# A change to a kernel

A Trainium2 kernel in Tile. Each change is traced through the code before it is run; then its result is given, and at the end why.

## The inputs

From the reference program:

~~~python
D_MODEL = 1024
BATCH = 1
SEQ = 512
DEPTH = 2
N_MIXERS = 4
DN_ALPHA = (2.0 * DEPTH) ** 0.25
DN_BETA = (8.0 * DEPTH) ** -0.25
LN_EPS = 1e-5
GDN_HEADS = 8
GDN_DK = D_MODEL // GDN_HEADS
GDN_DV = D_MODEL // GDN_HEADS
GDN_CONV = 4
GDN_CHUNK = 64
RET_HEADS = 4
RET_DK = D_MODEL // RET_HEADS
RET_DV = 2 * D_MODEL // RET_HEADS
RET_CHUNK = 128
RET_ROPE_BASE = 10000.0
GMLP_CHUNK = 128
GMLP_WIDTH = 2 * D_MODEL
GMLP_GROUPS = 8
SB_HEADS = 16
SB_DH = D_MODEL // SB_HEADS
SB_BLOCK = 128
FFN_HIDDEN = ((8 * D_MODEL // 3 + 255) // 256) * 256
FFN_CONV = 3
F32 = jnp.float32
DEPTH_2 = 1
HG_HEADS = 4
HG_HD = 128
HG_WIDTH = HG_HEADS * HG_HD
HG_CHUNK = 64
NSA_HEADS = 8
NSA_KV_HEADS = 2
NSA_HD = 64
NSA_GROUP = NSA_HEADS // NSA_KV_HEADS
NSA_WIDTH = NSA_HEADS * NSA_HD
NSA_KV_WIDTH = NSA_KV_HEADS * NSA_HD
N_BRANCH = 3
CMP_BLOCK = 32
CMP_STRIDE = 16
CMP_HIDDEN = 256
SLC_BLOCK = 64
SLC_TOPK = 16
SLC_Q_CHUNK = 64
WIN = 512
WIN_Q_BLOCK = 128
ROPE_DIM = NSA_HD // 4
def setup_inputs(seed=0):
    out = dict(first_inputs(seed))
    for name, value in second_inputs(seed + 1).items():
        if name != "x":
            out[name + "_2"] = value
    return out
def setup_inputs(seed=0):
    import zlib
    import numpy as np
    out = dict(_drawn_inputs(seed))
    spreads = {}
    factors = {'cond_b': 8.0,
     'ada_b': 4.429,
     'ffn_conv_b': 8.0,
     'gdn_norm_w': 8.0,
     'norm1_g_2': 6.833,
     'hg_norm_g_2': 22.073,
     'q_norm_g_2': 93.804,
     'k_norm_g_2': 30.593,
     'pe_cmp_2': 200.0,
     'norm2_g_2': 20.198,
     'conv_b_2': 20.775}
    for name, (base, spread) in spreads.items():
        noise = np.random.default_rng([zlib.crc32(name.encode()), seed]).standard_normal(out[name].shape)
        drawn = base * np.exp(spread * noise) if base else spread * noise
        out[name] = __import__('jax').numpy.asarray(drawn.astype(out[name].dtype))
    for name, factor in factors.items():
        out[name] = (out[name] * factor).astype(out[name].dtype)
    return out
~~~

## The kernel

This version passes the check below. Parts that the changes do not touch are left out, as marked.

~~~python
import math
from contextlib import ExitStack
from itertools import chain
import numpy as np
import concourse.bass as bass
import concourse.tile as tile
from concourse import mybir
from concourse._compat import with_exitstack
import concourse._compat as _compat
def _warn_once_fixed(msg, *args, **kwargs):
    kwargs.pop("level", None)
_compat.warn_once_per_call_stack = _warn_once_fixed
# ... lines 13 to 22 left out
OP = mybir.AluOpType
# ... lines 24 to 26 left out
T = 512
# ... lines 28 to 104 left out
def kernel_body(ctx: ExitStack, tc: tile.TileContext, a, out: bass.AP, stop=99):
# ... lines 106 to 120 left out
    V, A, G, PE = [Engine(e) for e in (nc.vector, nc.scalar, nc.gpsimd, nc.tensor)]
    def nosync(later, earlier):
        tc.add_manual_dep(later.ins, earlier.ins.name,
                          mybir.DependencyInfo(mybir.DependencyClass.NoSync, mybir.DependencyReason.DATA), reason="order")
    cpool = ctx.enter_context(tc.tile_pool(name="cpool", bufs=1))
    wpool = ctx.enter_context(tc.tile_pool(name="wpool", bufs=1))
    apool = ctx.enter_context(tc.tile_pool(name="apool", bufs=1))
    tpool = ctx.enter_context(tc.tile_pool(name="tpool", bufs=1))
    psum = ctx.enter_context(tc.tile_pool(name="psum", bufs=1, space=PSUM))
# ... lines 130 to 132 left out
    def act(o, i, func, **kw):
        name = SETS.get(func)
        if name is None:
            return A.activation(o, i, func, **kw)
        if table[0] != name:
            load = A.preload_act_table_set(name)
            for u in table[2]:
                nosync(load, u)
            table[:3] = [name, load, []]
        r = A.activation(o, i, func, **kw)
        nosync(r, table[1])
        table[2].append(r)
        return r
    UK = 2
# ... lines 147 to 160 left out
        return psum.tile([P, T], F32, name=name, tag="mm", bufs=4)
    def psp(name="ps"):
        return psum.tile([P, T], F32, name=name, tag="ps", bufs=4)
# ... lines 164 to 187 left out
        maskr[mi] = cpool.tile([P, P], F32R, name="maskr%d" % mi)
        V.tensor_copy(maskr[mi], mk)
    ones = cpool.tile([P, P], F32, name="ones")
    V.memset(ones, 1.0)
    zero1 = cpool.tile([P, 1], F32, name="zero1")
    V.memset(zero1, 0.0)
    keep = cpool.tile([P, T], F32, name="keep")
    V.memset(keep, 1.0)
    V.memset(keep[:, 0:T:P], 0.0)
    def ccol(v, name):
        t_ = cpool.tile([P, 1], F32, name=name)
        V.memset(t_, v)
        return t_
    eps_l = ccol(1e-5 / (ALPHA * ALPHA), "eps_l")
    eps_r = ccol(1e-6, "eps_r")
    for half, src in ((0, vec), (1, vecb)):
        pv = psp("pv")
        for k in range(3):
            PE.transpose(pv[:, k * P:(k + 1) * P], src[:, k * P:(k + 1) * P], ident)
        V.tensor_copy(vecT[:, half * 384:half * 384 + 384], pv[:, :384])
    def col(name, k=0, n=1):
        o = VOFF[name] + k
        return vecT[:, o:o + n]
    ahead = {}
    def wload(src, k0, nk, c0):
        raw = wpool.tile([P, UK, 256], F32, name="wr", tag="wr", bufs=4)[:, :nk]
        SP.dma_start(raw, rows(src[k0 * P:(k0 + nk) * P, c0:c0 + 256]))
        return raw
    def wunit(src, k0, nk, c0):
        raw = ahead.pop((k0, c0)) if (k0, c0) in ahead else wload(src, k0, nk, c0)
        tick()
        return split_unit(raw, nk, 256)
    def split_unit(raw, nk, n):
        hi = wpool.tile([P, UK, 256], F32R, name="wh", tag="wh", bufs=3)[:, :nk, :n]
        lo = wpool.tile([P, UK, 256], F32R, name="wl", tag="wl", bufs=3)[:, :nk, :n]
        act(hi, raw, AF.Copy)
        V.tensor_sub(lo, raw, hi)
        return hi, lo
    def mm3(ps, w, h, first, last):
        PE.matmul(ps, w[0], h[0], start=first, stop=False)
        PE.matmul(ps, w[0], h[1], start=False, stop=False)
        pace[1] = PE.matmul(ps, w[1], h[0], start=False, stop=last)
    def skew(jobs):
        for t in range(max(len(j) + u for u, j in enumerate(jobs))):
            for u in range(len(jobs)):
                if 0 <= t - u < len(jobs[u]):
                    jobs[u][t - u]()
            yield
# ... lines 236 to 241 stand in the diff
        kt = len(hs) if feed is None else 8
        def products(k, cells):
            h = hs[k]
            if gn or not late_low:
                for ps, hi, lo in cells:
                    mm3(ps, (hi, lo), h, k == 0, k == kt - 1)
                return
            for ps, hi, lo in cells:
                PE.matmul(ps, hi, h[0], start=k == 0, stop=False)
                PE.matmul(ps, lo, h[0], start=False, stop=False)
            for ps, hi, lo in cells:
                pace[1] = PE.matmul(ps, hi, h[1], start=False, stop=k == kt - 1)
        for gn, grp in enumerate(groups):
            pss = []
            for g in grp:
                pss.append([(mmp if len(pss) < 2 else psp)() for _ in range(2)])
            held = []
            for k0 in range(0, kt, UK):
                nk = min(UK, kt - k0)
                if len(hs) <= k0:
                    feed(k0)
                us = [wunit(src, k0, nk, g[0]) for g in grp]
                if split_last and gn == len(groups) - 1 and k0 >= kt - 2 * UK:
                    held += [(k0 + k, us[0][0][:, k], us[0][1][:, k]) for k in range(nk)]
                    continue
# ... lines 267 to 277 stand in the diff
                continue
            for _ in skew([evac(g[1] * 2 + n, pss[gi][n]) or [] for gi, g in enumerate(grp) for n in range(2)]):
                pass
    def dense_tm(hs, src, c0, evac):
        kt = len(hs)
        ps = [psum.tile([P, T], F32, name="mmt", tag="mm", bufs=4)[:, :256] for _ in range(4)]
        for k0 in range(0, kt, UK):
            hi, lo = wunit(src, k0, UK, c0)
            for k in range(k0, k0 + UK):
                for i in range(4):
                    ts = slice(i * P, (i + 1) * P)
                    hh, hl = hs[k][0][:, ts], hs[k][1][:, ts]
                    PE.matmul(ps[i], hh, hi[:, k - k0], start=k == 0, stop=False)
                    PE.matmul(ps[i], hh, lo[:, k - k0], start=False, stop=False)
                    pace[1] = PE.matmul(ps[i], hl, hi[:, k - k0], start=False, stop=k == kt - 1)
        for i in range(4):
            evac(i, ps[i])
    def split(src, pool=None, names=("hh", "hl")):
        pool = pool or (at, at)
        hi, lo = pool[0](F32R, names[0]), pool[1](F32R, names[1])
        act(hi, src, AF.Copy)
        V.tensor_sub(lo, src, hi)
        return hi, lo
    def affine_split(src, ca, cb, first=False):
        hi, lo = at(F32R, "hh"), at(F32R, "hl")
        f = tt("hf")
        a_, v_ = (f, hi) if first else (hi, f)
        V.tensor_scalar(v_, src, ca, cb, op0=OP.mult, op1=OP.add)
        act(a_, src, AF.Identity, bias=cb, scale=ca)
        table[3] = V.tensor_sub(lo, f, hi)
        return hi, lo
    def rsqrt_newton(dst, y0, v, eps, tmp):
        V.scalar_tensor_tensor(tmp, y0, -0.5, y0, op0=OP.mult, op1=OP.mult)
        V.scalar_tensor_tensor(tmp, v, eps, tmp, op0=OP.add, op1=OP.mult)
        V.scalar_tensor_tensor(dst, tmp, 1.5, y0, op0=OP.add, op1=OP.mult)
    X = cpool.tile([P, 8, T], F32, name="X")
    ecol = cpool.tile([P, 8], F32, name="ecol")
    e2col = cpool.tile([P, 8], F32, name="e2col")
    act(e2col, col("c_2", 0, 8), AF.Silu)
    mod = [cpool.tile([P, 48], F32, name=f"mod{l}") for l in range(3)]
    def rows_to_cols(ps, nblk, dst, bias, nq=4):
        sb = tt("rowsb")
        act(sb[:, :nblk * P], ps[:, :nblk * P], AF.Copy)
        pt = psp("pt")
        for b in range(nblk):
            PE.transpose(pt[:, b * P:(b + 1) * P], sb[:, b * P:(b + 1) * P], ident)
        V.tensor_tensor(dst.rearrange("p (q b) -> p b q", b=nblk),
                        pt[:, :nblk * P].rearrange("p (b r) -> p b r", b=nblk)[:, :, 0:P:P // nq],
                        bias.rearrange("p (q b) -> p b q", b=nblk), op=OP.add)
    pc = psp("pc")
# ... lines 328 to 355 left out
    for i in range(4):
        for hf in range(2):
            xt_ = at(name="xin")
            SP.dma_start(xt_, a["x"][0, i * P:(i + 1) * P, hf * T:(hf + 1) * T])
            xin.append(xt_)
# ... lines 361 to 365 left out
    def first_mod(b):
        pa = psp("pa")
        acc = aws[b, 0]
        if b:
            nosync(V.tensor_scalar(acc, acc, ecol[:, 0:1], None, op0=OP.mult), table[3])
            for k in range(1, 8):
                V.scalar_tensor_tensor(acc, aws[b, k], ecol[:, k:k + 1], acc, op0=OP.mult, op1=OP.add)
        for k in range(1 if b else 8):
            for u in range(2):
                PE.matmul(pa[64 * u:64 * u + 64, :256],
                          ones[:, :64] if b else ecol[:, k:k + 1].to_broadcast([P, 64]),
# ... lines 377 to 379 left out
        act(sb[:, :256], pa[:, :256], AF.Copy)
        pt = psp("pt")
# ... lines 382 to 385 left out
        V.tensor_tensor(m3, pt[:, :256].rearrange("p (j r) -> p j r", j=2)[:, :, 0:P:64], b3_, op=OP.add)
# ... lines 387 to 392 left out
    def ada_jobs(w, e, m, bname, vecs):
        for v in vecs:
            for n in (2 * v, 2 * v + 1):
                acc = []
                for k0 in range(0, 8, 2):
                    jobs.append((w, e, m, bname, n, k0, acc))
    def ada_step():
        if jobs:
# ... lines 401 to 403 left out
            late.append((jobs.pop(0), aw))
        if len(late) > 1 or (late and not jobs):
            (w, e, m, bname, n, k0, acc), aw = late.pop(0)
            if k0 == 0:
                acc.append(wpool.tile([P, T], F32, name="adacc", tag="adacc", bufs=2))
                paced(V.tensor_scalar(acc[0], aw[:, 0], e[:, 0:1], None, op0=OP.mult))
            else:
                V.scalar_tensor_tensor(acc[0], aw[:, 0], e[:, k0:k0 + 1], acc[0], op0=OP.mult, op1=OP.add)
            V.scalar_tensor_tensor(acc[0], aw[:, 1], e[:, k0 + 1:k0 + 2], acc[0], op0=OP.mult, op1=OP.add)
            if k0 == 6:
                q, v = n % 2, n // 2
                if q == 0:
                    adps[0] = psp("pad")
                ps = adps[0]
                PE.matmul(ps[64 * q:64 * q + 64], ones[:, :64], acc[0], start=True, stop=True,
                          tile_position=(0, 64 * q))
                if q == 1:
                    rows_to_cols(ps, 4, m[:, v * 8:(v + 1) * 8], col(bname, v * 8, 8), 2)
    def tick():
        cnt[0] += 1
        if cnt[0] % pace[0] == 0:
            ada_step()
    def ada_finish():
        while jobs or late:
            ada_step()
    for k in range(8):
        px = mmp("px")
        for i in range(4):
            PE.transpose(px[:, i * P:(i + 1) * P], xin[2 * i + k // 4][:, (k % 4) * P:(k % 4 + 1) * P], ident)
        act(X[:, k], px, AF.Copy)
    def out_x():
        for i in range(4):
            for hf in range(2):
                po = psp("po")
                for k in range(4):
                    PE.transpose(po[:, k * P:(k + 1) * P], X[:, hf * 4 + k, i * P:(i + 1) * P], ident)
                ob = tt("ob")
                if hf:
                    V.tensor_copy(ob, po)
                else:
                    act(ob, po, AF.Copy)
                SP.dma_start(out[0, i * P:(i + 1) * P, hf * T:(hf + 1) * T], ob)
    def plus1(dst, src):
        V.tensor_scalar(dst, src, 1.0, None, op0=OP.add)
    def residual_norm(hs, src, gcol):
        s1, s2, m0 = tt("s1"), tt("s2"), tt("m0")
        st = {}
        def square(j):
# ... lines 452 to 457 stand in the diff
                G.tensor_tensor(s1, X[:, 0], X[:, 1], op=OP.add)
# ... lines 459 to 480 stand in the diff
                PE.matmul(p2, ones, square(j), start=False, stop=j == 7)
        dense_fm(hs, src, [[(g * 256, g)] for g in range(4)], evac, split_last=True)
        p1, p2 = st["p"]
        d2, dl = tt("d2"), tt("dl")
        act(d2, p1, AF.Square, scale=1.0 / D)
        act(dl, p1, AF.Copy, scale=1.0 / D)
        var = tt("var")
        V.scalar_tensor_tensor(var, p2, 1.0 / D, d2, op0=OP.mult, op1=OP.subtract)
        y0 = tt("y0")
        act(y0, var, AF.Ln, bias=eps_l)
        act(y0, y0, AF.Exp, scale=-0.5)
        for j in range(8):
            if j < 2:
                V.tensor_sub(X[:, j], X[:, j], dl)
            else:
                G.tensor_tensor(X[:, j], X[:, j], dl, op=OP.subtract)
        rsqrt_newton(y0, y0, var, eps_l, d2)
        return y0
    def gain_cols(l, s):
        g1 = sm("g1", 8)
        V.tensor_scalar(g1, mod[l][:, s * 8:s * 8 + 8], 1.0 / ALPHA, 1.0 / ALPHA, op0=OP.mult, op1=OP.add)
        return g1
    def after_norm(y0, l, which, ml, sc, sh):
        o = (2 * l + which) * 8
        g, b = col("ln_g", o, 8), col("ln_b", o, 8)
        res = []
        if ml is not None:
            ca, cb = sm("ca", 8), sm("cb", 8)
            V.scalar_tensor_tensor(ca, mod[ml][:, sc * 8:sc * 8 + 8], 1.0, g, op0=OP.add, op1=OP.mult)
            V.scalar_tensor_tensor(cb, mod[ml][:, sc * 8:sc * 8 + 8], 1.0, b, op0=OP.add, op1=OP.mult)
            V.tensor_add(cb, cb, mod[ml][:, sh * 8:sh * 8 + 8])
        for j in range(8):
            V.tensor_mul(X[:, j], X[:, j], y0)
            if ml is not None:
                res.append(affine_split(X[:, j], ca[:, j:j + 1], cb[:, j:j + 1], j == 0))
        for j in range(8):
            r = act(X[:, j], X[:, j], AF.Identity, bias=b[:, j:j + 1], scale=g[:, j:j + 1])
            if ml is not None:
                nosync(r, table[3])
        return res
    def conv(ps, dst, taps, bias=None):
        K = len(taps)
        if bias is None:
            act(dst, ps, AF.Identity, scale=taps[K - 1])
        else:
            act(dst, ps, AF.Identity, scale=taps[K - 1], bias=bias)
        for s in range(1, K):
            V.scalar_tensor_tensor(dst[:, s:], ps[:, :T - s], taps[K - 1 - s], dst[:, s:],
                                   op0=OP.mult, op1=OP.add)
    def ffn(l, hs):
        gate = {}
        hid, hidb = {}, {}
        def ev(tag, ps):
            j = tag % 64
            def g0():
                gate[j] = tt("fgate")
                conv(ps, gate[j], [col("ffn_conv_w", l * 66 + t_ * 22 + j) for t_ in range(3)],
                     col("ffn_conv_b", l * 22 + j))
            def u1():
                if 8 <= j < 14:
                    if j % 2 == 0:
                        hidb[0] = bt(F32R, "ulb")
                    hl = hidb[0][:, j % 2]
                else:
                    hl = (zt if j >= 14 else at)(F32R, "ul")
                hid[j] = split(gate[j], (at, lambda *_: hl), ("uh", "ul"))
            if tag < 64:
                return [g0, lambda: act(gate[j], gate[j], AF.Silu)]
            return [lambda: V.tensor_mul(gate[j], gate[j], ps), u1]
# ... lines 550 to 556 stand in the diff
        w = a["gdn_w_in"]
        kT, qT, zT, vt = {}, {}, {}, {}
        ssq = cpool.tile([P, 64], F32, name="ssq")
        def taps(j):
            return [col("gdn_conv_w", t_ * 24 + j) for t_ in range(4)]
        def transposed(src):
            pt = psp("ptr")
            for c in range(4):
                PE.transpose(pt[:, c * P:(c + 1) * P], src[:, c * P:(c + 1) * P], ident)
            return pt
        def ev(tag, ps):
            kind, h = tag // 16, tag % 16
            if kind == 3:
                zT[h] = zt(name="zT")
                return [lambda: act(zT[h], ps, AF.Silu)]
            st = {}
            def s0():
                st["a"] = tt("gacc")
                conv(ps, st["a"], taps((8, 0, 16)[kind] + h))
            def s1():
                acc = d = st["a"]
                if kind < 2:
                    d = at(name="kT" if kind == 0 else "qT")
                    (kT if kind == 0 else qT)[h] = d
                act(d, acc, AF.Silu)
                st["pt"] = transposed(d)
            def s2():
                pt = st["pt"]
                if kind == 2:
                    vt[h] = at(name="vt")
                    V.tensor_tensor(vt[h].rearrange("p (c d) -> p c d", c=4), pt.rearrange("p (c d) -> p c d", c=4),
                                    b3(beta[:, h * 4:h * 4 + 4], P), op=OP.mult)
                    return
                junk = tt("junk")
                for c in range(4):
                    o = kind * 32 + h * 4 + c
                    act(junk[:, c * P:(c + 1) * P], pt[:, c * P:(c + 1) * P], AF.Square, accum_out=ssq[:, o:o + 1])
            return [s0, s1, s2]
        dense_fm(hs, w, [[(1024, 0), (1280, 1), (1536, 2)], [(1792, 3)]], ev, feed)
        pab = mmp("pab")
        for k0 in range(0, 8, 4):
            abw = wpool.tile([P, UK, 256], F32, name="wr", tag="wr", bufs=4).rearrange(
                "p a b -> p (a b)").rearrange("p (k n) -> p k n", k=4)
            V.memset(abw, 0.0)
            SP.dma_start(abw[:, :, :16], rows(w[k0 * P:(k0 + 4) * P, 4096:4112]))
            hi, lo = split_unit(abw.rearrange("p k n -> p (k n)").rearrange("p (a b) -> p a b", a=2), 2, 256)
            hi, lo = [x.rearrange("p a b -> p (a b)").rearrange("p (k n) -> p k n", k=4) for x in (hi, lo)]
            for k in range(4):
# ... lines 605 to 612 left out
        act(u[:16], pab[:16], AF.Identity, bias=par[:16, 0:1], scale=misc[:16, 0:1])
# ... lines 614 to 616 left out
        V.scalar_tensor_tensor(sp[:16], u[:16], 0.0, e1[:16], op0=OP.max, op1=OP.add)
        V.tensor_scalar(sp[:16], sp[:16], par[:16, 2:3], None, op0=OP.mult)
        V.tensor_tensor_scan(u[:16], keep[:16], sp[:16], 0.0, op0=OP.mult, op1=OP.add)
        pab2 = psp("pab2")
# ... lines 621 to 633 left out
        pgl = psp("pgl")
# ... lines 635 to 660 left out
        prt = psp("prt")
# ... lines 662 to 667 left out
        def decayed(h, lhs, rhs, roff, dst):
            pk = psp("pk")
            pr = psp("pr")
# ... lines 671 to 685 left out
        for h in range(8):
# ... lines 687 to 689 left out
            for b in range(4):
# ... lines 691 to 693 left out
                else:
                    act(diag[bs, 4 * h:4 * h + 4, :], u3[bs, :, bs], AF.Copy)
# ... lines 696 to 710 left out
        dense_fm(hs, w, [[(g * 256, 8 + g)] for g in range(4)], ev)
        l2norm(32)
        V.tensor_scalar(rq, rq, P ** -0.5, None, op0=OP.mult)
        dense_fm(hs, w, [[(2048 + g * 256, 16 + g)] for g in range(4)], ev)
# ... lines 715 to 718 left out
        def four(f, lhs, rhs):
            pq = psp("pq")
# ... lines 721 to 724 left out
        def acopy(pq):
            o = tt("tb")
            act(o, pq, AF.Copy)
# ... lines 728 to 747 left out
        dense_fm(hs, w, [[(3072 + g * 256, 24 + g)] for g in range(4)], ev)
# ... lines 749 to 759 left out
        def gated_norm(c):
# ... lines 761 to 765 left out
            def n1():
                act(ro, r2, AF.Ln, bias=eps_r)
                act(ro, ro, AF.Exp, scale=-0.5)
# ... lines 769 to 771 left out
            def scaled(h0):
                def f():
                    for h in range(h0, h0 + 2):
                        act(O[c, h], O[c, h], AF.Copy, scale=ro[:, h:h + 1])
# ... lines 776 to 782 left out
            def gated(h):
                def f():
# ... lines 785 to 787 left out
                    if c == 3:
                        res.append(split(zT[h]))
# ... lines 790 to 793 left out
        def step(c, h):
            cs, j, h0 = slice(c * P, c * P + P), h * 4 + c, h // 4 * 4
            d = {}
            def s0():
                if h == h0 and c < 3:
                    pk = psp("pkt")
# ... lines 800 to 802 left out
                    act(kts[c, h0], pk, AF.Copy)
# ... lines 804 to 809 left out
                p1, p2 = mmp("sc1"), psp("sc2")
                d["p"] = [p1[:, :P], p1[:, P:2 * P], p1[:, 2 * P:3 * P], p2[:, :P], p2[:, P:2 * P]]
                if c == 0:
                    d["rp"] = vt[h][:, cs]
                else:
# ... lines 815 to 818 left out
                    V.scalar_tensor_tensor(d["rp"], d["p"][0], brg[:, j:j + 1], vt[h][:, cs], op0=OP.mult, op1=OP.add)
                    act(d["oi"], d["p"][3], AF.Copy, scale=egc[:, j:j + 1])
            def s1():
# ... lines 822 to 826 left out
                act(d["vn"], d["p"][1], AF.Copy)
            def s2():
                if c < 3:
# ... lines 830 to 832 left out
                    else:
                        V.scalar_tensor_tensor(S[h], S[h], eglast[:, j:j + 1], d["p"][2], op0=OP.mult, op1=OP.add)
                PE.matmul(d["p"][4], Aq[h][:, cs], d["vn"], start=True, stop=True)
                if c == 0:
                    act(O[c, h], d["p"][4], AF.Copy)
                else:
                    V.tensor_add(O[c, h], d["oi"], d["p"][4])
                jk = qt("jk")
                act(jk, O[c, h], AF.Square, accum_out=oss[:, j:j + 1])
            return [s0, s1, s2]
        steps = [step(c, h) for c in range(4) for h in range(8)]
        strict[0] = True
        norms = []
        for t in range(len(steps) + 2):
            for u in range(3):
                if 0 <= t - u < len(steps):
                    steps[t - u][u]()
            for q in norms:
                for f in q.pop(0):
                    f()
            norms = [q for q in norms if q]
            if t >= 9 and (t - 9) % 8 == 0:
                norms.append(gated_norm((t - 9) // 8))
        for q in norms:
            for piece in q:
                for f in piece:
                    f()
        strict[0] = False
        return res
    def retention(hs):
        w = a["ret_w_in"]
        rot = bt(name="rot")
        SP.dma_start(rot[:, 0], consts[:, COFF["rcos"]:COFF["rcos"] + T])
        SP.dma_start(rot[:, 1], consts[:, COFF["rsin"]:COFF["rsin"] + T])
        gam = [bt(name="gam") for _ in range(2)]
        for i in range(2):
            o = COFF["gam"] + i * 2 * T
            SP.dma_start(gam[i], consts[:, o:o + 2 * T].rearrange("p (h t) -> p h t", h=2))
        R, held = {}, {}
        def ev_qk(j, ps):
            held[j] = ps
            if j % 2 == 0:
                return
            p1, p2 = held.pop(j - 1), held.pop(j)
            d1, d2 = at(name="rq1"), at(name="rq2")
            m2, m4 = tt("m2"), tt("m4")
            V.tensor_mul(d1, p1, rot[:, 0])
            V.tensor_mul(m2, p2, rot[:, 1])
            G.tensor_tensor(d1, d1, m2, op=OP.subtract)
            V.tensor_mul(d2, p1, rot[:, 1])
            V.tensor_mul(m4, p2, rot[:, 0])
            G.tensor_tensor(d2, d2, m4, op=OP.add)
            R[j - 1], R[j] = d1, d2
# ... lines 886 to 892 stand in the diff
            half = at(name="AT2") if h % 2 == 0 else half
            place = {0: tiles[0], 1: tiles[1][:, :384], 3: tiles[1][:, 384:], 2: half[:, (h % 2) * 256:(h % 2) * 256 + 256]}
            for j in range(4):
                n = T - j * P
                ps = psp("rsc")
                for d in range(2):
                    PE.matmul(ps[:, :n], R[8 + 2 * h + d][:, j * P:(j + 1) * P], R[2 * h + d][:, j * P:],
                              start=d == 0, stop=d == 1)
                V.tensor_mul(place[j], ps[:, :n], gam[h // 2][:, h % 2, :n])
                AT[h, j] = place[j]
        vv = {}
        def ev_v(cc):
            def f(i, ps):
                h, hf = cc // 2, cc % 2
                if hf == 0:
                    vv[i, h] = at(name="rv")
                act(vv[i, h][:, hf * 256:hf * 256 + 256], ps, AF.Copy)
            return f
        for cc in range(8):
            dense_tm(hs, w, 2048 + cc * 256, ev_v(cc))
        gate = {}
        spare = bt(name="rgb")
        def ev_g(j, ps):
            gate[j] = zt(name="rg") if j < 8 else at(name="rg") if j < 14 else spare[:, j - 14]
            act(gate[j], ps, AF.Silu)
        dense_fm(hs, w, [[(4096 + g * 256, g)] for g in range(8)], ev_g)
        res = []
        for h in range(4):
            o = []
            st, mv, rsd, tm = sm("bst", 24), sm("bmv", 8), sm("brs", 4), sm("btm", 4)
            for i in range(4):
                po = psp("rpo")
                for j in range(i + 1):
                    PE.matmul(po, AT[h, j][:, (i - j) * P:(i - j + 1) * P], vv[j, h], start=j == 0, stop=j == i)
                V.bn_stats(st[:, 6 * i:6 * i + 6], po)
                V.bn_aggr(mv[:, 2 * i:2 * i + 2], st[:, 6 * i:6 * i + 6])
                oi = tt("ro")
                act(oi, po, AF.Copy)
                o.append(oi)
            act(rsd, mv[:, 1:8:2], AF.Ln, bias=eps_r)
            act(rsd, rsd, AF.Exp, scale=-0.5)
            rsqrt_newton(rsd, rsd, mv[:, 1:8:2], eps_r, tm)
            for i in range(4):
                V.tensor_scalar(o[i], o[i], mv[:, 2 * i:2 * i + 1], rsd[:, i:i + 1], op0=OP.subtract, op1=OP.mult)
            for d in range(4):
                pt = psp("rpt")
                for i in range(4):
                    PE.transpose(pt[:, i * P:(i + 1) * P], o[i][:, d * P:(d + 1) * P], ident)
                g = gate[4 * h + d]
                V.tensor_mul(g, g, pt)
                res.append(split(g))
        return res
    def rms_split(gname, sc, sh, pr=None):
        ca = sm("ca", 8)
        V.scalar_tensor_tensor(ca, mod[2][:, sc * 8:sc * 8 + 8], 1.0, col(gname, 0, 8), op0=OP.add, op1=OP.mult)
        if pr is None:
            pr = psp("prms")
            for j in range(8):
                sq = tt("sq")
                act(sq, X[:, j], AF.Square)
                PE.matmul(pr, ones, sq, start=j == 0, stop=j == 7)
        var, y0, tm = tt("var"), tt("y0"), tt("tm")
        act(var, pr, AF.Copy, scale=1.0 / D)
        act(y0, pr, AF.Ln, bias=eps_r, scale=1.0 / D)
        act(y0, y0, AF.Exp, scale=-0.5)
        rsqrt_newton(y0, y0, var, eps_r, tm)
        res = []
        for j in range(8):
            t_ = tt("xr")
            V.tensor_mul(t_, X[:, j], y0)
            res.append(affine_split(t_, ca[:, j:j + 1], mod[2][:, sh * 8 + j:sh * 8 + j + 1], j == 0))
        return res
    def residual_gen(hs, src, gi, squares=None):
        s2 = tt("s2") if squares is not None else None
        def evac(j, ps):
            V.scalar_tensor_tensor(X[:, j], ps, mod[2][:, gi * 8 + j:gi * 8 + j + 1], X[:, j],
                                   op0=OP.mult, op1=OP.add)
            if squares is None:
                return
            sq = s2 if j == 0 else tt("sq")
            act(sq, X[:, j], AF.Square)
            if 0 < j < 6:
# ... lines 975 to 981 stand in the diff
    def residual2(*args):
        for _ in residual_gen(*args):
            pass
    def ffn2(hs):
        gate, hid, hidb = {}, {}, {}
        def taps(j):
            return [col("conv_w_2", t_ * 44 + j) for t_ in range(3)], col("conv_b_2", j)
        def ev(tag, ps):
            j = tag % 64
            acc = tt("facc")
            def g1():
                gate[j] = acc
                act(acc, acc, AF.Silu)
            def u2():
                if 8 <= j < 14:
                    if j % 2 == 0:
                        hidb[0] = bt(F32R, "ulb")
                    hl = hidb[0][:, j % 2]
                else:
                    hl = (zt if j >= 14 else at)(F32R, "ul")
                hid[j] = split(gate[j], (at, lambda *_: hl), ("uh", "ul"))
            if tag < 64:
                return [lambda: conv(ps, acc, *taps(j)), g1]
            return [lambda: conv(ps, acc, *taps(22 + j)),
                    lambda: G.tensor_tensor(gate[j], gate[j], acc, op=OP.mult), u2]
# ... lines 1007 to 1013 stand in the diff
        paced(SP.dma_start(posi, a["positions_2"].rearrange("o (i p) -> p (o i)", p=P)))
        posf = cpool.tile([P, 4], F32, name="posf")
        V.tensor_copy(posf, posi)
        inv = cst("inv")
        ang, rn, rs, rc = [cpool.tile([P, 4, 8], F32, name="rope%d" % i) for i in range(4)]
        V.tensor_tensor(ang, posf.unsqueeze(2).to_broadcast([P, 4, 8]), inv.unsqueeze(1).to_broadcast([P, 4, 8]),
                        op=OP.mult)
        magic = 12582912.0
        V.tensor_scalar(rn, ang, 1.0 / (2.0 * math.pi), magic, op0=OP.mult, op1=OP.add)
        V.tensor_scalar(rn, rn, magic, None, op0=OP.subtract)
        c1 = 6.28125
        c2 = float(np.float32(np.floor((2.0 * math.pi - c1) * 2.0 ** 19) / 2.0 ** 19))
        c3 = 2.0 * math.pi - c1 - c2
        for cv in (c1, c2, c3):
            V.scalar_tensor_tensor(ang, rn, -cv, ang, op0=OP.mult, op1=OP.add)
        V.tensor_scalar(rc, ang, math.pi / 2, None, op0=OP.add)
        V.tensor_scalar(rn, rc, math.pi, None, op0=OP.is_gt)
        V.scalar_tensor_tensor(rc, rn, -2.0 * math.pi, rc, op0=OP.mult, op1=OP.add)
        pi_ = 3.1415925
        for r_ in (ang, rc):
            V.tensor_scalar(r_, r_, pi_, -pi_, op0=OP.min, op1=OP.max)
        act(rs, ang, AF.Sin)
        act(rc, rc, AF.Sin)
        gq = cpool.tile([P, 64], F32, name="gq")
        gk = cpool.tile([P, 192], F32, name="gk")
        paced(SP.dma_start(gq, a["q_norm_g_2"].to_broadcast([P, 64])))
        paced(SP.dma_start(gk, a["k_norm_g_2"].rearrange("o b d -> o (b d)").to_broadcast([P, 192])))
        V.tensor_scalar(gq, gq, 0.125, None, op0=OP.mult)
        lbc = cpool.tile([P, 4, 4], F32, name="lbc")
        l0, l1 = col("lb_logits_2", 0, 4), col("lb_logits_2", 4, 4)
        lb, olb, lnolb, ltm = [lbc[:, i] for i in range(4)]
        paced(V.tensor_tensor(ltm, l0, l1, op=OP.max))
        V.tensor_sub(lb, l0, ltm)
        V.tensor_sub(olb, l1, ltm)
        act(lb, lb, AF.Exp)
        act(olb, olb, AF.Exp)
        V.tensor_add(olb, olb, lb)
        V.reciprocal(olb, olb)
        V.tensor_mul(lb, lb, olb)
        V.tensor_scalar(olb, lb, -1.0, 1.0, op0=OP.mult, op1=OP.add)
        act(lnolb, olb, AF.Ln)
        return rs, rc, gq, gk, lb, olb, lnolb
    def mixer2(hs):
        w = a["w_in_2"][0]
        rs, rc, gq, gk, lb, olb, lnolb = tables
        imask = bt(I32, "imask").rearrange("p a (l t) -> p (a l) t", t=P)
        SP.dma_start(imask, a["imask"])
        hq, hk, hb, hg, hv = {}, {}, {}, {}, {}
        def ev_h(tag, ps):
            kind, h = tag // 8, tag % 8
            if kind == 0:
                z, e = tt("hz"), tt("he")
                hk[h], hb[h] = at(name="hk"), at(name="hb")
                def s0():
                    act(z, ps, AF.Copy)
                    V.scalar_tensor_tensor(e, z, -1.0, z, op0=OP.mult, op1=OP.min)
                    act(e, e, AF.Exp)
                def s1():
# ... lines 1072 to 1074 left out
                def s2():
                    act(hk[h], hk[h], AF.Exp, bias=lnolb[:, h:h + 1])
                    act(e, e, AF.Exp)
                def s3():
                    act(e, e, AF.Ln, bias=lb[:, h:h + 1], scale=olb[:, h:h + 1])
                    V.tensor_tensor_scan(hb[h], keep, e, 0.0, op0=OP.mult, op1=OP.add)
                return [s0, s1, s2, s3]
# ... lines 1082 to 1091 left out
        def ev_kv(br):
            def f(i, ps):
# ... lines 1094 to 1097 left out
                act(K[i][:, br * P:(br + 1) * P], ps[:, :P], AF.Copy)
                if br == 0:
                    act(K[i][:, 384:], ps[:, P:], AF.Copy)
                else:
                    act(VV[i][:, br - 1, :, 0:64], ps[:, P:].rearrange("p (g d) -> p g d", g=2), AF.Copy)
                if br == 2:
                    sq = tt("nsq")
                    G.tensor_tensor(sq[:, :384], K[i][:, :384], K[i][:, :384], op=OP.mult)
                    V.tensor_reduce(ssk[:, i * 6:i * 6 + 6], sq[:, :384].rearrange("p (n d) -> p n d", d=64),
                                    axis=AX.X, op=OP.add)
            return f
        def ev_q(hf):
            def f(i, ps):
                if hf == 0:
                    Q[i] = at(name="nQ")
                act(Q[i][:, hf * 256:(hf + 1) * 256], ps, AF.Copy)
                if hf == 1:
                    sq = tt("nsq")
                    G.tensor_tensor(sq, Q[i], Q[i], op=OP.mult)
                    V.tensor_reduce(ssq_[:, i * 8:i * 8 + 8], sq.rearrange("p (n d) -> p n d", d=64),
                                    axis=AX.X, op=OP.add)
            return f
        def nsa_norm(ss, r_):
# ... lines 1121 to 1123 left out
            act(r_, r_, AF.Exp, scale=-0.5)
# ... lines 1125 to 1150 left out
        act(gz[:32], pg[:32], AF.Copy)
        dense_fm(hs, w, [[(512, 0), (768, 1)]], ev_h)
# ... lines 1153 to 1157 left out
        pgt = psp("pgt")
# ... lines 1159 to 1172 left out
        for kv in range(2):
            yts.append(at(name="ycmp"))
        for i in range(4):
# ... lines 1176 to 1186 left out
            pc_ = psp("pcmp")
# ... lines 1188 to 1190 left out
            for kv in range(2):
                y3 = yts[kv].rearrange("p (g t) -> p g t", g=2)
                V.tensor_copy(y3[0:64, :, i * 64:(i + 1) * 64], pcv[0:64, kv, :, 0:P:2])
                act(y3[64:128, :, i * 64:(i + 1) * 64], pcv[64:128, kv, :, 1:P:2], AF.Copy)
# ... lines 1195 to 1198 left out
            act(kh_r[:, :, 0, :], s3, AF.Copy)
# ... lines 1200 to 1203 left out
            for src, dst in ((kh, KT1), (kl, KT2)):
                pk = psp("pkt")
                for n in range(4):
                    PE.transpose(pk[:, n * P:(n + 1) * P], src[:, n * P:(n + 1) * P], ident)
                for br in range(2):
# ... lines 1209 to 1212 left out
                    else:
                        act(o, ps3, AF.Copy)
        dense_fm(hs, w, [[(0, 4)], [(256, 5)]], ev_h)
        nsa_norm(ssq_, rnq)
        QT1 = {}
        for i in range(4):
# ... lines 1219 to 1222 left out
            for g in range(2):
# ... lines 1224 to 1226 left out
                act(qv[:, :, 0, :], s3, AF.Copy)
                V.tensor_tensor(qv[:, :, 1, :], s3, qv[:, :, 0, :], op=OP.subtract)
                pq = psp("pqT")
# ... lines 1230 to 1232 left out
                act(QT1[i, g], pq, AF.Copy)
        def ev_hi(hf):
            def f(i, ps):
                if hf == 0:
                    hv[i] = at(name="hv")
                act(hv[i][:, hf * 256:hf * 256 + 256], ps, AF.Copy)
# ... lines 1239 to 1241 left out
        dense_fm(hs, w, [[(1536, 8)], [(1792, 9)]], ev_h)
        kc = []
        vcm = at(name="vcm")[:, :130].rearrange("p (g d) -> p g d", g=2)
        def compress():
            nonlocal kc
            for kv in range(2):
                for g in range(2):
                    y = yts[kv][:, g * 256:(g + 1) * 256]
                    for half in range(2):
                        o = xk[kv][half][:, :, g * 32:g * 32 + 31]
                        yy = y[:, half * 8:half * 8 + 248].rearrange("p (n l) -> p l n", l=8)
                        V.tensor_tensor(o, yy, col("pe_cmp_2", kv * 16 + half * 8, 8).unsqueeze(2).to_broadcast([P, 8, 31]),
                                        op=OP.add)
                        V.memset(xk[kv][half][:, :, g * 32 + 31:g * 32 + 32], 0.0)
            yield
            pw = psp("pw1")
            for k0 in range(0, 16, 2):
                raw = []
                for kv in range(2):
                    raw.append(wpool.tile([P, UK, 256], F32, name="wr", tag="wr", bufs=4))
# ... lines 1262 to 1270 left out
            ph = psp("pch")
# ... lines 1272 to 1276 left out
            for kv in range(2):
                w2.append(wpool.tile([P, UK, 256], F32, name="wr", tag="wr", bufs=4)[:, :, :128].rearrange(
# ... lines 1279 to 1282 left out
            pk2, pv2 = psp("pk2"), psp("pv2")
# ... lines 1284 to 1292 left out
            act(kc[0], pk2[:, :64], AF.Copy)
# ... lines 1294 to 1299 left out
        def hgrn_head(h):
# ... lines 1301 to 1305 left out
            def job(l):
# ... lines 1307 to 1315 left out
                def s1():
                    xv, = views(d[l])
                    act(xv[:, :, 1, :], xv[:, :, 1, :], AF.Exp)
                    act(xv[:, :, 0, :], xv[:, :, 0, :], AF.Exp, scale=-1.0)
                def s2():
# ... lines 1321 to 1332 left out
                return [nop, nop, nop, s3, s4] if l == 7 else [s0, s1, s2, s3, s4]
            def state():
# ... lines 1335 to 1342 left out
                def s1():
                    act(d["ke"], d["ke"], AF.Exp)
                def s2():
                    V.tensor_mul(d["ke"], d["ke"], k)
                    G.tensor_tensor(d["qe"], d["qe"], q, op=OP.mult)
                def s3():
# ... lines 1349 to 1352 left out
                    act(d["ke"][:, :384], pt[:, :384], AF.Copy)
                def s4():
# ... lines 1355 to 1360 left out
                    for c in (1, 2):
                        cs = slice(c * P, c * P + P)
                        V.scalar_tensor_tensor(S[:, cs], S[:, (c - 1) * P:c * P], eb[:, c:c + 1], pS[:, cs],
                                               op0=OP.mult, op1=OP.add)
                return [s0, s1, s2, s3, nop, s4]
            def out():
                ss, r_, tm = sm("hss", 4), sm("hr", 4), sm("htm", 4)
                def o0():
# ... lines 1369 to 1376 left out
                    act(d["o"], d["po"], AF.Copy)
# ... lines 1378 to 1383 left out
                def o3():
                    act(r_, ss, AF.Ln, bias=eps_r)
                    act(r_, r_, AF.Exp, scale=-0.5)
                def o4():
                    rsqrt_newton(r_, r_, ss, eps_r, tm)
                def o5():
                    for c in range(4):
                        cs = slice(c * P, c * P + P)
                        act(d["o"][:, cs], d["o"][:, cs], AF.Copy, scale=r_[:, c:c + 1])
# ... lines 1393 to 1397 left out
                def o7():
                    hout[h] = (at(F32R, "hh"), at(F32R, "hl"))
                    act(hout[h][0], hg[h], AF.Copy)
# ... lines 1401 to 1427 left out
        st = {}
        turns = [(g, i) for g in range(2) for i in range(4)]
        def score_stream():
            for turn, (g, i) in enumerate(turns):
# ... lines 1432 to 1435 left out
                act(q2[:64], q1[:64], AF.Copy)
                nm = sm("nm", 12).rearrange("p (r b) -> p r b", b=3)
                last = None
                for r0 in range(0, 4, w):
                    for br in range(2):
# ... lines 1441 to 1447 left out
                        if last:
                            V.tensor_reduce(*last, axis=AX.X, op=OP.max, negate=True)
# ... lines 1450 to 1459 left out
                V.tensor_reduce(*last, axis=AX.X, op=OP.max, negate=True)
                yield
                V.tensor_reduce(nm[:, :, 0], p3, axis=AX.X, op=OP.max, negate=True)
# ... lines 1463 to 1467 left out
                pm = mmp("nmt")
                for r in range(4):
                    PE.transpose(pm[:, r * P:(r + 1) * P], mx[:, r, :], ident)
                act(q2[64:], pm[64:], AF.Copy)
                st[g, i] = q2
# ... lines 1473 to 1484 left out
        def item(g, i, b, j, den, setup):
# ... lines 1486 to 1488 left out
            def s0():
                if setup:
                    setup()
                q1, q2 = QT1[i, g], st[g, i]
                ps = psp("nst")
# ... lines 1494 to 1508 left out
            def s1():
                if j == 0:
                    den["po"] = psp("npo")[:, :260].rearrange("p (r d) -> p r d", r=4)
# ... lines 1512 to 1520 left out
            def s2():
# ... lines 1522 to 1525 left out
                if b == 0:
                    for r in range(4):
                        act(acc[:, r], po[:, r, :64], AF.Copy, scale=t_[:, r, b:b + 1])
# ... lines 1529 to 1531 left out
            def s3():
                if b:
                    G.tensor_tensor(den["acc"], den["acc"], d["x"], op=OP.add)
            return [s0, s1, s2, s3] if last else [s0, s1]
        def gather(g):
            for kt in range(2):
# ... lines 1538 to 1542 left out
                act(hi, pt, AF.Copy)
                V.tensor_sub(lo, pt, hi)
                nout.append((hi, lo))
        def attention(score):
# ... lines 1547 to 1549 left out
            for t_ in range(n + 3):
                if t_ < n:
                    while its[t_][0] not in st:
# ... lines 1553 to 1558 left out
                while owed >= 1:
# ... lines 1560 to 1576 left out
    hs = []
    def feed(k0):
        first_mod(k0 // 2)
        plus1(sc1[:, k0:k0 + 2], mod[0][:, 8 + k0:10 + k0])
        for k in (k0, k0 + 1):
            hs.append(affine_split(X[:, k], sc1[:, k:k + 1], mod[0][:, k:k + 1]))
    hs = gdn(hs, feed)
    if stop == 0:
        for k in range(8):
            V.tensor_add(X[:, k], hs[k][0], hs[k][1])
# ... lines 1587 to 1589 left out
    hs = after_norm(y0, 0, 0, 0, 4, 3)
# ... lines 1591 to 1597 left out
    hs = after_norm(y0, 0, 1, 1, 1, 0)
# ... lines 1599 to 1602 left out
    hs = retention(hs)
    y0 = residual_norm(hs, a["ret_w_out"], gain_cols(1, 2))
    hs = after_norm(y0, 1, 0, 1, 4, 3)
# ... lines 1606 to 1613 left out
    hs = rms_split("norm1_g_2", 1, 0)
    hs = mixer2(hs)
    if stop == 5:
        for k in range(8):
            V.tensor_add(X[:, k], hs[k][0], hs[k][1])
        return out_x()
    squares = []
    residual2(hs, a["w_out_2"][0, T:], 2, squares)
    if stop == 6:
        return out_x()
    hs = rms_split("norm2_g_2", 4, 3, squares[0])
    ffn2(hs)
    out_x()
_USED = ["x", "cond_w", "ada_w", "ffn_up", "ffn_down", "gdn_w_in", "gdn_a_log", "gdn_dt_bias", "gdn_w_out",
         "ret_w_in", "ret_w_out", "positions_2", "w_ada_2", "w_in_2", "q_norm_g_2", "k_norm_g_2",
         "w_cmp1_2", "w_cmp2_2", "w_out_2", "w_up_2", "w_down_2"]
def build(inputs, stop=99):
# ... lines 1631 to 1635 left out
    for name, k in VEC:
        v = np.asarray(inputs["ada_b"])[int(name[-1])] if name in ("ada_b0", "ada_b1") else np.asarray(inputs[name])
        parts.append(v.reshape(k, P))
    parts.append(np.zeros((VROWS - sum(k for _, k in VEC), P), np.float32))
# ... lines 1640 to 1654 left out
~~~

## The check

Each version is built for the chip and then run in the instruction-level simulator with its race detector on. The run must end, and the outputs must be finite and agree with the reference within bounds. A version can fail by a data race, a semaphore race, a deadlock, NaN or inf, wrong values, a read of memory that it has not written, or a refusal by the build. The simulator fills memory that was never written with NaN and refuses most reads of bytes that still belong to an earlier tile. Tile gives a tile its slot at its first write; tiles of one tag take their slots in the order in which the code first writes them, while other ready work may be reordered; a deadlock over slots is found when the kernel is built. The race detector takes semaphore waits and drains, with what follows from them, as order. Queue order serves between TensorE's matmuls and transposes, except in the row-tile case below; on another engine it does not order a compute instruction's write after an earlier compute instruction's read, whatever the distance. It also counts as data races, when nothing orders them, two engines on one PSUM bank and 32-partition quadrant, reads included; two matmuls from different row tiles of one tiling mode into one bank and quadrant; and two Pool instructions in which different Q7 cores both read or both write the same 16 partitions, the cores being counted from each operand's start partition. A wait on an engine's compute instruction covers its earlier compute instructions. Most reads of SBUF or PSUM bytes last written under another tensor's name are refused, padding included.

## Change 1, to the kernel above

~~~diff
--- before.py
+++ after.py
@@ -236,6 +236,7 @@
     def dense_fm(*args, **kw):
         for _ in dense_gen(*args, **kw):
             pass
+    later = []
     def dense_gen(hs, src, groups, evac, feed=None, split_last=False, late_low=False):
         if callable(hs):
             hs = hs()
@@ -267,11 +268,17 @@
                 for k in range(nk):
                     products(k0 + k, [(pss[gi][n], hi[:, k, n * P:n * P + P], lo[:, k, n * P:n * P + P])
                                       for gi, (hi, lo) in enumerate(us) for n in range(2)])
+                for x in later:
+                    x[0] -= 1
+                while later and later[0][0] <= 0:
+                    later.pop(0)[1]()
                 yield
             if held:
                 for n in range(2):
                     for k, hi, lo in held:
                         products(k, [(pss[0][n], hi[:, n * P:n * P + P], lo[:, n * P:n * P + P])])
+                    while later:
+                        later.pop(0)[1]()
                     for f in evac(grp[0][1] * 2 + n, pss[0][n]) or []:
                         f()
                 yield
@@ -452,6 +459,22 @@
             sq = s2 if j == 0 else tt("sq")
             act(sq, X[:, j], AF.Square)
             return sq
+        def shift():
+            pm = psp("pm")
+            PE.matmul(pm, ones, s1, start=True, stop=True)
+            act(m0, pm, AF.Copy, scale=1.0 / 512)
+            for i in range(8):
+                V.tensor_sub(X[:, i], X[:, i], m0)
+        def squares():
+            V.scalar_tensor_tensor(s1, m0, -4.0, s1, op0=OP.mult, op1=OP.add)
+            for i in range(4):
+                sq = square(i)
+                if i:
+                    V.tensor_add(s2, s2, sq)
+        def sums():
+            p1, p2 = st["p"] = psp("p1"), psp("p2")
+            PE.matmul(p1, ones, s1, start=True, stop=False)
+            PE.matmul(p2, ones, s2, start=True, stop=False)
         def evac(j, ps):
             V.scalar_tensor_tensor(X[:, j], ps, gcol[:, j:j + 1], X[:, j], op0=OP.mult, op1=OP.add)
             if j == 1:
@@ -459,22 +482,12 @@
             elif j in (2, 3, 4, 5):
                 G.tensor_tensor(s1, s1, X[:, j], op=OP.add)
             if j == 3:
-                pm = psp("pm")
-                PE.matmul(pm, ones, s1, start=True, stop=True)
-                act(m0, pm, AF.Copy, scale=1.0 / 512)
-                for i in range(8):
-                    V.tensor_sub(X[:, i], X[:, i], m0)
-                V.scalar_tensor_tensor(s1, m0, -4.0, s1, op0=OP.mult, op1=OP.add)
-                for i in range(4):
-                    sq = square(i)
-                    if i:
-                        V.tensor_add(s2, s2, sq)
+                later.append([1, shift])
+                later.append([2, squares])
             if j in (4, 5):
                 V.tensor_add(s2, s2, square(j))
             if j == 5:
-                p1, p2 = st["p"] = psp("p1"), psp("p2")
-                PE.matmul(p1, ones, s1, start=True, stop=False)
-                PE.matmul(p2, ones, s2, start=True, stop=False)
+                later.append([2, sums])
             if j > 5:
                 p1, p2 = st["p"]
                 PE.matmul(p1, ones, X[:, j], start=False, stop=j == 7)
@@ -550,7 +563,7 @@
         groups = [[(0, 0), (FF, 32)]]
         for g in range(1, 11):
             groups += [[(g * 256, g)], [(FF + g * 256, 32 + g)]]
-        dense_fm(hs, a["ffn_up"][l], groups, ev)
+        dense_fm(hs, a["ffn_up"][l], groups, ev, late_low=True)
         g2 = gain_cols(l, 5)
         return residual_norm([hid[j] for j in range(22)], a["ffn_down"][l], g2)
     def gdn(hs, feed):
@@ -886,7 +899,7 @@
         order = []
         for h in range(4):
             order += [(1024 + h * 256, 4 + h), (h * 256, h)]
-        dense_fm(hs, w, [order[:2]] + [[o] for o in order[2:]], ev_qk)
+        dense_fm(hs, w, [order[:2]] + [[o] for o in order[2:]], ev_qk, late_low=True)
         AT = {}
         for h in range(4):
             tiles = [at(name="AT") for _ in range(2)]
@@ -975,7 +988,7 @@
                 V.tensor_add(s2, s2, sq)
             if j == 5:
                 squares.append(psp("prms"))
-                PE.matmul(squares[0], ones, s2, start=True, stop=False)
+                later.append([1, lambda: PE.matmul(squares[0], ones, s2, start=True, stop=False)])
             if j > 5:
                 PE.matmul(squares[0], ones, sq, start=False, stop=j == 7)
         return dense_gen(hs, src, [[(g * 256, g)] for g in range(4)], evac, split_last=squares is not None)
@@ -1007,7 +1020,7 @@
         groups = [[(0, 0), (FF, 32)]]
         for g in range(1, 11):
             groups += [[(g * 256, g)], [(FF + g * 256, 32 + g)]]
-        dense_fm(hs, a["w_up_2"][0], groups, ev)
+        dense_fm(hs, a["w_up_2"][0], groups, ev, late_low=True)
         residual2([hid[j] for j in range(22)], a["w_down_2"][0], 5)
     def small_tables():
         posi = cpool.tile([P, 4], I32, name="posi")
~~~

### Trace

1. The diff, hunk by hunk.
 - `later = []`: one list shared by every `dense_gen` call.
 - `dense_gen` main loop: after each unit's products the counters drop by one and due entries run. In the held branch, every entry runs after the products of column `n` and before its `evac`.
 - `residual_norm`: the blocks of j == 3 and j == 5 become `shift`, `squares` and `sums`. They touch `s1`, `s2`, `m0`, X, and tag "ps" for pm, p1 and p2.
 - `residual_norm` evac: appends [1, shift], [2, squares] and [2, sums].
 - `ffn`, `retention` and `ffn2`: `late_low=True` on three `dense_fm` calls.
 - `residual_gen`: the first matmul into `squares[0]` becomes a deferred entry with count 1.

2. Counter run for `residual_norm` after gdn: kt = 8, UK = 2, four groups. Group 1 ends with evac 2 and 3, giving later = [[1, shift], [2, squares]]. In group 2 at k0 = 0, the counts fall to 0 and 1. `while later and later[0][0] <= 0` runs shift and stops at the 1. At k0 = 2 squares falls to 0 and runs. At k0 = 4 and 6 the list is empty. Evac 4 and 5 follow, so squares precedes `square(4)`.

3. The last group at kt = 8: evac 5 left [2, sums]. `k0 >= kt - 2 * UK` is k0 >= 4, and those trips `continue` past the counter. At k0 = 0 the count is 1; at k0 = 2 it is 0 and sums runs. Evac 6 then finds `st["p"]`. With kt = 16 or 22, group 3 has 6 or 9 unheld trips, so sums again runs on the second.

4. Can a short input skip the counter? `residual2(hs, a["w_out_2"][0, T:], 2, squares)` reads rows from 512 on. If that leaves four tiles, kt = 4, then kt - 2*UK = 0 and every trip of the last group is held. The entry then runs at `while later: later.pop(0)[1]()`, after the products of n = 0 and before evac 6, whose matmul has `start=False`. The start matmul is therefore issued first on PE for any kt. Calls with `squares is None` return from evac early and append nothing, so no entry leaks into another generator.

5. Values moved by deferral. Originally the mean over X used s1 = X0+..+X3, then subtracted m0 from all eight tiles, before evac 4. Shift now runs in group 2, still before evac 4 to 7, so X4 to X7 are shifted before their residual is added, as before. Does anything read X in the window? The products use hs, weights and `pss`; in the printed code they do not read X. `s1 += -4*m0` is in squares, ahead of the Pool add for j = 4. Evac 5 adds X5 into s1 and the square into s2 before sums is appended. Sums covers j = 0 to 5, and evac 6 and 7 add the rest with stop at 7. The arithmetic is the same.

6. First writes. `m0` is written by `act(m0, pm, ...)` before the subtractions and squares read it. `s2` is first written by `square(0)`, via `sq = s2 if j == 0`, before `if i: V.tensor_add(s2, s2, sq)`. `s1` is written by the Pool add at j == 1. Operands are legal: the Pool touches only SBUF, and pm is read by ScalarE. The two sum matmuls keep `start=True` with [P, T] outputs of 512 fp32, exactly one bank each. p1 and p2 are separate tiles, so one clear of has_written bits, which the Trainium skill's PSUM page says covers the bank, cannot hit the other's sum.

7. Are the "ps" slots enough, at four? In group 2 pm lives briefly beside a possible "pad" and its "pt": three. In group 3 p1 and p2 stand from k0 = 2, with "pad" and "pt" making four; the old code had p1 and p2 open from evac 5, so the interval shrank. The main accumulators of these one-entry groups come from `mmp`, tag "mm". A pad opened before p1 can still finish: rows_to_cols takes the fourth slot, and its reads need neither p1 nor p2.

8. The tt scratch: `m0` and `s1` now live across a unit, and `tick()` may bring "rowsb" between shift and squares. The definition of `tt` is left out, so its slots cannot be counted. In the printed code s1, m0, s2, rowsb and one sq are five live tiles at once; retention's `ro` tiles and the norm tail already hold several together. The waits in the window depend only on earlier PE, ScalarE and VectorE work, so the printed lines show no cycle.

9. `late_low` path. For gn == 0: hi·h0 with `start=k == 0`, lo·h0, then, over all cells, hi·h1 with `stop=k == kt - 1`. Per cell that gives the same three products, with the start first. At k = 0 the four cells are four tiles: two "mm" and two "ps". Each start clears only its own bank. At a middle k, say 5, all matmuls accumulate. At the last k the stop sits on the cell's final product. For groups after the first, `gn or not late_low` is true and mm3 runs as before. The first-write order across the "mm" and "ps" tiles is unchanged, since the first loop visits the cells in the same order.

10. Does the longer hold on weights starve "wh"/"wl" at bufs=3? A unit pair takes two; products(k0) and products(k0+1) finish on the pair before the next `split_unit` pair is written in program order. The third slot takes the next first unit, and the fourth write waits for the oldest unit's last matmul, which needs only h[1], written earlier by VectorE. That closes. `pace[1]` is still set by the last matmul of the loop.

11. Races: X is written by VectorE in shift, read by ScalarE in squares, and read by the Pool in evac. All go through Tile tiles, whose dependencies get semaphores. The new neighbours on PE are pm or sums between products, to other banks. ones is a full 128-row operand, so no second row tile meets in a bank. `later` adds no manual dependencies.

12. Forecast: no step led to a failure. The riskiest new access is evac 6's `start=False` matmul into p1/p2 or `squares[0]`. It is closed by `while later: later.pop(0)[1]()` standing before the evac in the held branch, and by the counter reaching zero on the second unheld trip. The unseen `tt` slot count is the remaining doubt. The version should pass.

Verdict before the run: it passes the check (chance of passing: 88 in 100).

### Result

The version passed the check.

## Why change 1 passed

A near version read memory that it had not written, or went out of bounds:

~~~text
RuntimeError: Attempt to read data for psum tensor prms_17957 (id: 780) accessed memory that's potentially conflicting with
  - nst_17668 (line 163, id: 765)
~~~

From that version to this one:

~~~diff
--- before.py
+++ after.py
@@ -278,4 +278,6 @@
                     for k, hi, lo in held:
                         products(k, [(pss[0][n], hi[:, n * P:n * P + P], lo[:, n * P:n * P + P])])
+                    while later:
+                        later.pop(0)[1]()
                     for f in evac(grp[0][1] * 2 + n, pss[0][n]) or []:
                         f()
~~~

The fragile place is `residual2(hs, a["w_out_2"][0, T:], 2, squares)`. The second mixer's `gather` appends `nout` twice for each of two groups, so kt is likely 4, and `k0 >= kt - 2 * UK` is `k0 >= 0`. Both trips of the last group then `continue` past the counter, although evac 5 has just appended `[1, lambda: PE.matmul(squares[0], ones, s2, start=True, stop=False)]`. Only `while later: later.pop(0)[1]()` in the held branch issues that matmul, after the products of n = 0 and before evac 6 runs `PE.matmul(squares[0], ones, sq, start=False, ...)`.

The near version lacks exactly these two lines. Its message names `prms` conflicting with `nst`: the bank still held an attention score tile. The read is likely evac 6's accumulating matmul, which is the first access to `squares[0]` when the start matmul is missing; the message names tensors and not instructions. The rule is in the check and the message: most reads of bytes that still belong to an earlier tile are refused, this one among them. The PSUM page adds that a matmul without `first_mm` accumulates where the bit is set.

`residual_norm` takes 8, 16 or 22 tiles, so its last group has 2, 6 or 9 unheld trips and `sums` runs at count 2 regardless.

On a chip. No chip run of this version is shown, and a pass in the simulator leaves that open.

The trace in hindsight. Step 4 decided it: it found the four-tile input with no unheld trip and the drain before evac 6, which is what the near version's message confirms. It put kt = 4 as a condition; `nout` and `NSA_WIDTH`, which is 8 * 64 = 512 or four tiles, support it; the shape of `w_out_2` is not printed.

Two steps are false. Step 9 says "two "mm" and two "ps"": `len(pss) < 2` holds at 0 and at 1, so both entries of the first group take `mmp`, four "mm" tiles, which is the tag's `bufs=4`. The conclusion about separate banks stands.

Step 8 says that the waits in the window depend only on PE, ScalarE and VectorE work, but the matmul in `shift` reads `s1`, which the Pool adds of evac 1 to 3 wrote, so it waits on the Pool too. That work is earlier as well, so the printed lines still show no cycle.

Step 8 also rested on the left-out definition of `tt`; the pass settles that doubt for the build and the simulator.

To carry over. When a start matmul is deferred to a counter in a loop, run the loop with the shortest input: if every remaining trip skips the counter, check that something issues the start before the first `start=False` matmul.
